# A change to a kernel

A Trainium2 kernel in raw Bass. Each change is traced through the code before it is run; then its result is given, and at the end why.

## The inputs

From the reference program:

~~~python
D_MODEL = 1024
BATCH = 1
SEQ = 512
DEPTH = 1
DEC_BATCH = 8
DEC_SEQ = 1
PAST_LEN = 2048
PAGE_SIZE = 128
H_A = 4
DK_A = 128
DV_A = 128
W_QK_A = H_A * DK_A
W_V_A = H_A * DV_A
C_CONV = 2 * W_QK_A + W_V_A
CONV_W = 4
CHUNK = 64
H_B = 8
HD_B = 64
W_B = H_B * HD_B
MOBA_BLOCK = 256
MOBA_TOPK = 3
Q_BLOCK = 64
ROPE_THETA = 500000.0
ROT_DIM = HD_B // 4
D_FF = 4 * D_MODEL
EPS = 1e-6
SPLIT_SIZES = (C_CONV, W_V_A, H_A, H_A, W_B, W_B, W_B, D_MODEL, D_MODEL)
N_IN = C_CONV + W_V_A + 2 * H_A + 3 * W_B + 2 * D_MODEL
F32 = jnp.float32
kernel_name = 'hybrid_gated_delta_moba_step'
_drawn_inputs = setup_inputs
def setup_inputs(seed: int = 0) -> dict:
    key = jax.random.key(seed)
    keys = jax.random.split(key, 20)
    n_pages = PAST_LEN // PAGE_SIZE
    n_pool = (DEC_BATCH * n_pages * 5) // 4
    def normal(k, shape, scale):
        return jax.random.normal(k, shape, F32) * scale
    def gain(k, shape):
        return 1.0 + normal(k, shape, 0.02)
    perm = jax.random.permutation(keys[4], n_pool)
    page_table = perm[:DEC_BATCH * n_pages].reshape(DEC_BATCH, n_pages).astype(jnp.int32)
    dt = jnp.exp(jax.random.uniform(keys[9], (DEPTH, H_A), F32, math.log(1e-3), math.log(1e-1)))
    return {
        'x_prompt': normal(keys[0], (BATCH, SEQ, D_MODEL), 1.0),
        'x_sample': normal(keys[1], (DEC_BATCH, DEC_SEQ, D_MODEL), 1.0),
        'cache_k': normal(keys[2], (DEPTH, n_pool, PAGE_SIZE, H_B, HD_B), 1.0),
        'cache_v': normal(keys[3], (DEPTH, n_pool, PAGE_SIZE, H_B, HD_B), 1.0),
        'page_table': page_table,
        'state_delta': normal(keys[5], (DEPTH, DEC_BATCH, H_A, DK_A, DV_A), 0.05),
        'state_conv': normal(keys[6], (DEPTH, DEC_BATCH, CONV_W - 1, C_CONV), 1.0),
        'norm1_w': gain(keys[7], (DEPTH, D_MODEL)),
        'w_in': normal(keys[8], (DEPTH, D_MODEL, N_IN), D_MODEL ** -0.5),
        'conv_w': normal(keys[10], (DEPTH, CONV_W, C_CONV), CONV_W ** -0.5),
        'a_log': jnp.log(jax.random.uniform(keys[11], (DEPTH, H_A), F32, 1.0, 16.0)),
        'dt_bias': dt + jnp.log(-jnp.expm1(-dt)),
        'delta_norm_w': gain(keys[12], (DEPTH, DV_A)),
        'w_proj_a': normal(keys[13], (DEPTH, W_V_A, D_MODEL), W_V_A ** -0.5),
        'w_proj_b': normal(keys[14], (DEPTH, W_B, D_MODEL), W_B ** -0.5),
        'w_out': normal(keys[15], (DEPTH, D_MODEL, D_MODEL), D_MODEL ** -0.5),
        'norm2_w': gain(keys[16], (DEPTH, D_MODEL)),
        'w_up': normal(keys[17], (DEPTH, D_MODEL, D_FF), D_MODEL ** -0.5),
        'w_down': normal(keys[18], (DEPTH, D_FF, D_MODEL), D_FF ** -0.5),
        'norm_f_w': gain(keys[19], (D_MODEL,)),
    }
def setup_inputs(seed=0):
    import zlib
    import numpy as np
    out = dict(_drawn_inputs(seed))
    spreads = {}
    factors = {'delta_norm_w': 65.478,
     'norm2_w': 9.353,
     'norm_f_w': 23.397,
     'cache_k': 4.447,
     'cache_v': 4.073}
    for name, (base, spread) in spreads.items():
        noise = np.random.default_rng([zlib.crc32(name.encode()), seed]).standard_normal(out[name].shape)
        drawn = base * np.exp(spread * noise) if base else spread * noise
        out[name] = jnp.asarray(drawn.astype(out[name].dtype))
    for name, factor in factors.items():
        out[name] = (out[name] * factor).astype(out[name].dtype)
    return out
~~~

## The kernel

This version passes the check below. Parts that the changes do not touch are left out, as marked.

~~~python
from contextlib import ExitStack
import numpy as np
import concourse.bass as bass
from concourse import mybir
ALU = mybir.AluOpType
ACT = mybir.ActivationFunctionType
AX = mybir.AxisListType
F32 = mybir.dt.float32
F32R = mybir.dt.float32r
I32 = mybir.dt.int32
U8 = mybir.dt.uint8
P = 128
DM = 1024
SEQ = 512
NS = 8
NT = SEQ + NS
KT = DM // P
# ... lines 18 to 45 left out
U_OUT = U_MERGE + 8
U_MLP = U_OUT + 8
NU = U_MLP + 64
K_ID, K_ONE, K_TRI, K_CAUS, K_LT8, K_ROPE = 0, 128, 256, 384, 512, 576
K_PAGE = K_ROPE + 5 * ROT
K_PICK = K_PAGE + HB
K_N = K_PICK + 4
# ... lines 53 to 93 left out
    for half in range(2):
# ... lines 95 to 138 left out
def hybrid_step(nc, const_f, const_m, x_prompt, x_sample, cache_k, cache_v, page_table, state_delta, state_conv,
# ... lines 140 to 147 left out
    with ExitStack() as ctx:
# ... lines 149 to 162 left out
        yy = at("yy", [P, 4, DM], F32, split_at + 16384 + 16640)
        ht_at = pos[0]
        ht = at("ht", [P, KT, NT])
# ... lines 166 to 170 left out
        cf = at("cf", [P, K_N])
# ... lines 172 to 177 left out
        rstd = at("rstd", [P, 8])
# ... lines 179 to 214 left out
        eps = at("eps", [P, 1])
# ... lines 216 to 266 left out
        mh = at("mh", [P, KT, NT], F32R, r1)
        ml = at("ml", [P, KT, NT], F32R, r1 + 16640)
# ... lines 269 to 271 left out
        sqh = at("sqh", [P, 2, NT], F32, r1 + 33280)
        ssum = at("ssum", [P, NT], F32, r1 + 37440)
        rel = at("rel", [P, 2, NT], F32, r1 + 39520)
        uu = at("uu", [P, 2, NT], F32, r1 + 43680)
        ys = at("ys", [NS, DM], F32, r1 + 61568)
        assert r1 + 82208 <= 229376, r1 + 82208
        ps = ctx.enter_context(nc.psum_tensor("ps", [P, 8 * 512], F32))
        def bank(b, n=512, rows=P):
            return ps[0:rows, b * 512:b * 512 + n]
        def unit_ps(b):
            return ps[:, b * 1024 + 256:b * 1024 + 256 + NT]
        ident, ones = cf[:, K_ID:K_ID + P], cf[:, K_ONE:K_ONE + P]
        def sem(name):
            return ctx.enter_context(nc.semaphore(name))
        def bc(ap, shape):
            return ap.broadcast_to(shape)
        (c_landed, x_landed0, x_landed1, x_landed2, x_landed3, x_landed4, pt_landed, st_landed, stored, stored_kv,
         stored_cs, ht_kept, ht_landed, id_landed, wr_landed, qb_kept, qb_landed, qb_rest) = [sem(n) for n in (
            "c_landed", "x_landed0", "x_landed1", "x_landed2", "x_landed3", "x_landed4", "pt_landed", "st_landed",
            "stored", "stored_kv", "stored_cs", "ht_kept", "ht_landed", "id_landed", "wr_landed", "qb_kept", "qb_landed", "qb_rest")]
# ... lines 292 to 294 left out
        a_own, v_own, g_own = sem("a_own"), sem("v_own"), sem("g_own")
        w_split_hi, w_split_lo, unit_done = sem("w_split_hi"), sem("w_split_lo"), sem("unit_done")
        unit_out = sem("unit_out")
        names = """x_squares eps_set x_roots y_ready y_turned ht_turned ht_out xn_ready xh_out xl_out mq_turned mt_out mts_out vn_out rope_k
            k_prod k_red tap_out conv_out th_out silu_out tm_turned tm_out qk_turned qk_out att_sums att_max att_exp pt_turned
            pt_out att_pv onb_h_out onb_l_out sel_turned pv_done sq_out sq_red gb_sums
            dec_in dec_n dec_t gl_out q_scaled qg_scaled k_scaled k_ready q_turned qt_out qg_turned
            qgt_out ktr_turned kt_out kk_sums an_ready qk_sums qkt_ready eye_in d_ready e_turned e_out lv_q0 lv_q1 lv_q_out0 lv_q_out1
# ... lines 303 to 309 stand in the diff
                z_out2 sm_ms ssr_in z_out3 sm_kq sm_bc sm_dlt sm_oms sel_red bias_ready lg_biased row_sums den_out
                sm_on sm_onl os_ready os_l inv_ready""".split(),
            "scalar": """sig_out sp_out egc_out sm_eg sm_tanh sm_sq ssr_out sm_rows0 sm_rows1 sm_osq tail_out0 tail_out1 tail_out2
                lg_exp own_exp sm_oroot sm_oh os_h""".split(),
            "tensor": """fw_turned scr_turned ba_turned gc_sums sm_sums sm_bcast sm_kv0 sm_kv1 sm_turned tail_turned0
                sm_osum tail_turned1 tail_turned2 sel2_turned bias_sums den_sums ss_sums""".split(),
        }
        once_sem = {engine: sem(f"{engine}_steps") for engine in once}
        once_at = {name: (engine, i) for engine, steps in once.items() for i, name in enumerate(steps)}
# ... lines 319 to 342 left out
        def load_unit(eng, u):
            if u >= 4:
                eng.wait_ge(S_lo, u - 3)
            for half, src in enumerate(w_source(u)):
                eng.dma_start(w_raw[:, u % 4, 4 * half:4 * half + 4, :], src).then_inc(w_landed[u % 4], 16)
        S_hi, S_lo = w_split_hi, w_split_lo
        def split_high(act, u, base=0):
# ... lines 350 to 353 left out
            act.activation(w_high[:, u % 2], w_raw[:, s], ACT.Copy).then_inc(S_hi, 1)
# ... lines 355 to 376 left out
        def turned_half(k, half):
            first = 2048 * (1 - half) + 256 * k
# ... lines 379 to 391 left out
        def _(sp):
            sp.dma_start(cf[:, 0:P], const_f[:, 0:P]).then_inc(id_landed, 16)
# ... lines 394 to 398 left out
            sp.dma_start(cf[:, P:], const_f[:, P:]).then_inc(c_landed, 16)
# ... lines 400 to 406 left out
            sp.dma_start(sc_sample[0, :, 0:2, :], state_conv[0, :, 1:3, :]).then_inc(stored, 16)
# ... lines 408 to 426 left out
            def old_states(*parts):
                for dst, first, last in parts:
                    dst = dst.rearrange("p b h e -> p (b h) e") if last - first > 1 else dst
                    sp.dma_start(dst, state_delta[0, first:last].rearrange("b h d e -> d (b h) e")).then_inc(st_landed, 16)
# ... lines 431 to 454 left out
            for g in range(groups, GROUPS):
                key_group(g)
                if g == groups + 1:
                    sp.wait_ge(S["pt_turned"], NA)
                    sp.wait_ge(S["att_pv"], NA)
                    sp.wait_ge(S["att_turned"], 4)
                    old_states((sts[:, 3], 3, 4), (st[:], 4, 6), (sts7[:], 7, 8))
            page_regs = [sp.alloc_register(f"value_page{i}") for i in range(2)]
            def value_group(b, r):
                turn, part = b % 4, r // 2
                first = 16 * b + 4 * (2 * (r % 2) ^ (turn & 2)) + part
                sp.reg_load(page_regs, pt[0:1, first:first + 5:4])
# ... lines 467 to 477 left out
            for u in range(U_MERGE, U_MLP):
# ... lines 479 to 490 left out
                if u >= U_OUT:
                    j = u - U_OUT
                    sp.wait_ge(S["mix_ready"], j + 1)
                    sp.dma_start(ht[:, j], ht_dram[:, j]).then_inc(ht_landed, 16)
            def load_mlp(i, first, up, down):
                sp.wait_ge(S_lo, first + (U_MLP + i - 3))
                for half in range(2):
                    if i < 8:
                        src = w_up[0][512 * half:512 * half + 512, up(i * P, P)]
                    else:
                        src = w_down[0][down(512 * half, 512), (i - 8) * P:(i - 7) * P]
                    sp.dma_start(w_raw[:, (U_MLP + i) % 4, 4 * half:4 * half + 4, :],
                                 src.rearrange("(k p) m -> p k m", p=P)).then_inc(w_landed[(U_MLP + i) % 4], 16)
            for i in range(16):
                load_mlp(i, 0, lambda at, n: slice(at, at + n), lambda at, n: slice(at, at + n))
# ... lines 506 to 518 stand in the diff
        def _(g):
            g.wait_ge(qb_landed, 16)
            link = Link(g, g_own)
            rope = cf[:, K_ROPE:K_PAGE].rearrange("p (t c) -> p t c", t=5)
            def rotate(x, cos, sin, tmp):
                x1, x2 = x[..., 0:HALF], x[..., HALF:ROT]
                link(g.tensor_tensor(tmp[0], x1, cos, ALU.mult))
                link(g.tensor_tensor(tmp[1], x2, sin, ALU.mult))
                link(g.tensor_tensor(tmp[2], x2, cos, ALU.mult))
                link(g.tensor_tensor(tmp[3], x1, sin, ALU.mult))
                link(g.tensor_tensor(x1, tmp[0], tmp[1], ALU.subtract))
                return g.tensor_tensor(x2, tmp[2], tmp[3], ALU.add)
# ... lines 531 to 547 left out
            def new_row_taps():
# ... lines 549 to 552 left out
                for i in range(CW - 1):
                    link(g.tensor_tensor(xp4[:, :, :, i], xp4[:, :, :, i], bc(wcv[:, :, i:i + 1], [P, 12, NS]), ALU.mult))
                    ins = g.tensor_tensor(cvs[:], cvs[:], xp4[:, :, :, i], ALU.add)
# ... lines 556 to 559 left out
            def new_row_silu():
                g.wait_ge(*done("sm_tanh"))
                link(g.tensor_tensor(xp4[:, :, :, 0], xp4[:, :, :, 0], cvs[:], ALU.mult))
                g.tensor_tensor(cvs[:], cvs[:], xp4[:, :, :, 0], ALU.add).then_inc(S["bd_out"], 1)
# ... lines 564 to 619 left out
            for stage, c in delta_order():
                if stage == "decays" and c >= 2:
                    upper_decays(c)
                if stage == "turn":
# ... lines 624 to 627 left out
                    g.tensor_tensor(vv, vv, wide(beta[:, c]), ALU.mult).then_inc(S["v_scaled"], 1)
# ... lines 629 to 642 left out
            g.wait_ge(unit_done, U_MLP + 2)
            g.wait_ge(st_landed, 16 * 8)
            for i in range(8):
                if i == 4:
                    g.wait_ge(unit_done, U_MLP + 9)
# ... lines 648 to 652 left out
                g.tensor_tensor(state[:, part], state[:, part], outer, ALU.add).then_inc(S["sd_out"], 1)
            g.wait_ge(S["ys_out"], 1)
            g.wait_ge(S["yf_inv"], 2)
            g.tensor_tensor(ys[:], ys[:], bc(rstd[0:NS, 4:5], [NS, DM]), ALU.mult).then_inc(S["ys_done"], 1)
        @block.scalar
        def _(act):
# ... lines 659 to 667 left out
            for i, t in enumerate(TILES):
# ... lines 669 to 673 left out
                A(rstd[0:n, t:t + 1], ss[0:n, t:t + 1], ACT.Sqrt, bias=eps[0:n]).then_inc(S["x_roots"], 1)
# ... lines 675 to 678 left out
            for half in range(2):
                act.wait_ge(S["y_turned"], 3 + 2 * half)
                for i, k in enumerate(SPLIT_ORDER):
                    act.wait_ge(S["xl_out"], KT * half + max(i, 1))
                    A(token_half(xh[:, k], half), turned_half(k, half), ACT.Copy,
                      scale=fw[:, R_N1 + k:R_N1 + k + 1]).then_inc(S["xh_out"], 1)
            split_high(act, 1)
            def kept_raw(i):
# ... lines 687 to 689 left out
                A(ht[:, 4 * part:4 * part + 4, t * P:t * P + n],
                  bank(7).rearrange("p (k c) -> p k c", k=4)[:, :, 0:n], ACT.Copy).then_inc(S["ht_out"], 1)
            def turned_out(m):
# ... lines 693 to 697 left out
                A(dst, src, ACT.Copy).then_inc(S["mt_out"], 1)
                A(mts[:, m * P:(m + 1) * P], bank(6, P, NS), ACT.Copy).then_inc(S["mts_out"], 1)
# ... lines 700 to 762 left out
            def turned_probs(n):
# ... lines 764 to 767 left out
                A(probt[:, n % 2, 0:M], bank(6, M), ACT.Copy).then_inc(S["pt_out"], 1)
# ... lines 769 to 777 left out
            def attention_high(c):
                act.wait_ge(S["att_turned"], c + 1)
                if c == 0:
                    act.wait_ge(stored_kv, 64)
                A(onb_h[:, :, c * P:(c + 1) * P], turn_bank.rearrange("p (t c) -> p t c", t=4),
                  ACT.Copy).then_inc(S["onb_h_out"], 1)
# ... lines 784 to 786 left out
            for n in range(NA):
# ... lines 788 to 814 left out
                if n == 28:
                    act.wait_ge(S["bd_out"], 2)
                    A(sn2[:], cvs[:, 0:8, :].rearrange("p t b -> p (t b)"), ACT.Square).then_inc(*did("sm_sq"))
                if n >= 24 and n % 2 == 0:
# ... lines 819 to 823 left out
                    A(sqc[:].rearrange("p a d -> p (a d)"), tm[:, c, 0:2 * HA * DA], ACT.Square).then_inc(S["sq_out"], 1)
# ... lines 825 to 835 left out
            A(sn2[:], sn2[:], ACT.Sqrt).then_inc(*did("ssr_out"))
# ... lines 837 to 840 left out
            def gate(n):
# ... lines 842 to 847 left out
                A((gate_a if n < 8 else gate_b)[:, n % 8], gate_ps(n), ACT.Tanh, scale=0.5).then_inc(S["gate_out"], 1)
# ... lines 849 to 854 left out
            for i, (stage, c) in enumerate(delta_order()):
# ... lines 856 to 859 left out
                if stage == "decays":
# ... lines 861 to 868 left out
                    A(An[:, p], An[:, p], ACT.Exp, scale=-1.0).then_inc(S["dec_n"], 1)
                    act.wait_ge(S["dec_n"], c + 1)
                    A(glx[:, c, HA:], An[:, p, :, P - 1], ACT.Copy).then_inc(S["gl_out"], 1)
                elif stage == "turn":
                    act.wait_ge(S["q_turned"], c + 1)
                    A(Dm[:, p], X, ACT.Copy).then_inc(S["qt_out"], 1)
                    act.wait_ge(S["ktr_turned"], c + 1)
                    A(Em[:, p], Y, ACT.Copy).then_inc(S["kt_out"], 1)
                elif stage == "products":
                    act.wait_ge(S["qk_sums"], c + 1)
                    A(Dm[:, p], bc(ident.rearrange("p (o t) -> p o t", o=1), [P, HA, P]), ACT.Copy).then_inc(S["eye_in"], 1)
                elif stage == "start":
                    act.wait_ge(S["e_turned"], c + 1)
                    A(Em[:, p], Y, ACT.Copy).then_inc(S["e_out"], 1)
                    act.wait_ge(S["qg_turned"], c + 1)
                    A(qgt[:, p], X, ACT.Copy).then_inc(S["qgt_out"], 1)
                elif stage.startswith("left"):
                    if lv > 1:
                        act.wait_ge(S[f"lv_d{p}"], (LEVELS - 2) * rep + lv - 1)
                        if lv < LEVELS - 1:
                            A(Dm[:, p], Y, ACT.Copy).then_inc(S[f"lv_d_out{p}"], 1)
                        else:
                            A(Dm[0:64, p, :, 0:64], Y[0:64, :, 0:64], ACT.Copy).then_inc(S[f"lv_d_out{p}"], 1)
                    act.wait_ge(S[f"lv_q{p}"], n_lv)
                    if lv < LEVELS - 1:
                        A(sq_[p][:], X, ACT.Copy).then_inc(S[f"lv_q_out{p}"], 1)
                    else:
                        A(sq_[p][0:64, :, 64:P], X[0:64, :, 64:P], ACT.Copy).then_inc(S[f"lv_q_out{p}"], 1)
                elif stage == "inverse_k":
                    act.wait_ge(S["wt_sums"], c + 1)
                    A(Dm[:, p], X, ACT.Copy).then_inc(S["wt_out"], 1)
                elif stage == "new_v":
                    act.wait_ge(S["vn_sums"], c + 1)
                    A(An[:, p], Y, ACT.Copy).then_inc(S["vn_new"], 1)
                elif stage == "new_state":
                    act.wait_ge(S["o_sums"], c + 1)
                    A(sq_[p][:], Y, ACT.Square).then_inc(S["osq_out"], 1)
                elif stage == "normalise":
                    act.wait_ge(S["on_ms"], c + 1)
                    A(on_st[:, p], on_st[:, p], ACT.Sqrt).then_inc(S["on_root"], 1)
                elif stage == "keep_out":
# ... lines 910 to 912 left out
                    A(ona_h[:, :, c * P:(c + 1) * P], An[:, p], ACT.Copy).then_inc(S["ona_h_out"], 1)
                for what, k in filled[i]:
                    if what == "gate" and k % 4 == 3:
                        gate(k // 4)
                    elif what == "sm_rows":
                        act.wait_ge(*done(f"sm_kv{k}"))
                        act.wait_ge(S["k_prod"], 40)
                        A(srow[:, k], bank(6 + k, 512, S_ROWS), ACT.Copy).then_inc(*did(f"sm_rows{k}"))
                    elif what == "sm_osq":
                        act.wait_ge(*done("sm_dlt"))
                        A(sn[:], so[:], ACT.Square).then_inc(*did("sm_osq"))
                    elif what == "sm_oroot":
                        act.wait_ge(*done("sm_oms"))
                        A(sn[:], sn[:], ACT.Sqrt).then_inc(*did("sm_oroot"))
                    elif what == "sm_oh":
                        act.wait_ge(*done("sm_on"))
                        A(ona_h[:, :, SEQ:NT], sn[:].rearrange("p (h b) -> p h b", h=HA), ACT.Copy).then_inc(*did("sm_oh"))
                    elif what == "lg_exp":
                        act.wait_ge(*done("lg_biased"))
                        A(lg[:], lg[:], ACT.Exp, scale=ATT_SCALE).then_inc(*did("lg_exp"))
                        A(own[:], own[:], ACT.Exp, scale=ATT_SCALE).then_inc(*did("own_exp"))
                    elif what == "tail_out":
                        act.wait_ge(*done(f"tail_turned{k}"))
                        act.wait_ge(S["k_prod"], 24)
                        A(cst[:, 512 * k:512 * k + 512], bank(6, 512, 3 + NS), ACT.Copy).then_inc(*did(f"tail_out{k}"))
# ... lines 938 to 942 left out
            act.dma_start(sd_prompt[0, 0].rearrange("h d e -> d h e"), st[:, NCH % 2]).then_inc(stored, 16)
# ... lines 944 to 947 left out
            A(onb_h[:, :, SEQ:NT], s4[:, 0:32].rearrange("p (c b) -> p c b", c=4), ACT.Copy).then_inc(*did("os_h"))
            gate(15)
            for j in range(8):
                split_high(act, U_MERGE + j + 2)
                act.wait_ge(S["mix_ready"], j + 1)
                A(mh[:, j], mx_[:], ACT.Copy, scale=0.5).then_inc(S["mh_out"], 1)
            for j in range(8):
                split_high(act, U_OUT + j + 2)
                act.wait_ge(S["h_out"], j + 1)
                if j >= 2:
                    act.wait_ge(S["ssum_ready"], j - 1)
                A(sqh[:, j % 2], ht[:, j], ACT.Square).then_inc(S["sq2_out"], 1)
                A(xh[:, j], ht[:, j], ACT.Copy, scale=fw[:, R_N2 + j:R_N2 + j + 1]).then_inc(S["hx_h"], 1)
            def mlp(g, last=False):
                for i in range(16):
                    if 1 <= i <= 8:
                        act.wait_ge(S["uu_ready"], g * 8 + i)
                        A(mh[:, i - 1], uu[:, (i - 1) % 2], ACT.Copy).then_inc(S["uh_out"], 1)
                    if not (last and i >= 14):
                        split_high(act, U_MLP + i + 2, g * 16)
                    if i < 8:
                        act.wait_ge(unit_done, g * 16 + (U_MLP + i + 1))
                        A(rel[:, i % 2], unit_ps((U_MLP + i) % 2), ACT.Relu).then_inc(S["rel_out"], 1)
                        act.wait_ge(S["rel_out"], g * 8 + (i + 1))
# ... lines 972 to 981 stand in the diff
            act.wait_ge(S["sd_out"], 8)
# ... lines 983 to 995 stand in the diff
                act.dma_start(y_prompt[0, t * P:(t + 1) * P, :], yy[:, t]).then_inc(stored, 16)
        @block.vector
        def _(v):
            link = Link(v, v_own)
            TT, TS, STT = v.tensor_tensor, v.tensor_scalar, v.scalar_tensor_tensor
            link(v.memset(ba[:], 0.0))
            v.memset(eps[:], EPS).then_inc(S["eps_set"], 1)
            for i, t in enumerate(TILES):
                n = P if t < 4 else NS
                v.wait_ge(S["x_roots"], i + 1)
                link(v.reciprocal(rstd[0:n, t:t + 1], rstd[0:n, t:t + 1]))
                TS(yn[0:n, t, :], xin[0:n, t, :], rstd[0:n, t:t + 1], None, ALU.mult).then_inc(S["y_ready"], 1)
                if i == 1:
                    v.wait_ge(*done("fw_turned"))
                    link(v.tensor_copy(fw[:], ps[:, 1024:1024 + R_N]))
                    TS(fw[:, R_CW:R_NF], fw[:, R_CW:R_NF], 0.5, None, ALU.mult).then_inc(*did("fw_out"))
                    v.wait_ge(*done("fw_out"))
                    v.wait_ge(S["y_turned"], 1)
                    TT(xn[:, 0, 0:KT * NS].rearrange("p (k b) -> p k b", k=KT),
                       ps[:, 0:KT * NS].rearrange("p (k b) -> p k b", k=KT),
                       bc(fw[:, R_N1:R_N1 + KT].rearrange("p (k o) -> p k o", o=1), [P, KT, NS]), ALU.mult)\
# ... lines 1017 to 1019 left out
            TT(xl[:, :, SEQ:NT], xn[:, 0, 0:KT * NS].rearrange("p (k b) -> p k b", k=KT),
               xh[:, :, SEQ:NT].bitcast(F32), ALU.subtract).then_inc(S["xl_out"], 1)
            split_low(v, 0)
            for half in range(2):
                for i, k in enumerate(SPLIT_ORDER):
                    v.wait_ge(S["xh_out"], KT * half + i + 2)
                    STT(token_half(xl[:, k], half), turned_half(k, half), fw[:, R_N1 + k:R_N1 + k + 1],
                        token_half(xh[:, k], half).bitcast(F32), ALU.mult, ALU.subtract).then_inc(S["xl_out"], 1)
# ... lines 1028 to 1087 left out
            for u, (kind, j, _) in enumerate(UNITS1[:U_C]):
# ... lines 1089 to 1109 left out
                if u == 8:
# ... lines 1111 to 1117 left out
                    TS(nbeta[:], beta[:], -1.0, None, ALU.mult).then_inc(*did("gate_ready"))
# ... lines 1119 to 1125 left out
            def normalise_rows(q_t):
                v.wait_ge(S["att_exp"], HB * (q_t + 1))
                if q_t:
                    v.wait_ge(S["att_norm"], q_t)
                link(v.reciprocal(rrs[:], rs[:, HB * q_t:HB * (q_t + 1)]))
                if q_t:
                    v.wait_ge(S["att_turned"], q_t)
                v.wait_ge(S["att_pv"], HB * (q_t + 1))
                TT(att_n[:].rearrange("p (h d) -> p h d", h=HB), rows_bank.rearrange("p (h d) -> p h d", h=HB),
                   bc(rrs[:].rearrange("p (h o) -> p h o", o=1), [P, HB, DB]), ALU.mult).then_inc(S["att_norm"], 1)
# ... lines 1136 to 1146 left out
            for n in range(NA):
# ... lines 1148 to 1169 left out
                if n >= 25 and n % 2:
                    c = (n - 25) // 2
                    v.wait_ge(S["sq_out"], c + 1)
                    v.tensor_reduce(qks[:, c], sqc[:], AX.X, ALU.add).then_inc(S["sq_red"], 1)
# ... lines 1174 to 1178 left out
            TS(sn2[:], bank(4, 64), EPS, None, ALU.add).then_inc(*did("sm_ms"))
            v.wait_ge(S["sq_red"], NCH)
            TS(qks[:], qks[:], EPS, None, ALU.add).then_inc(*did("ssr_in"))
# ... lines 1182 to 1201 left out
            def new_outputs():
                v.wait_ge(*done("sm_turned"))
                turned = ps[:, 6 * 512:8 * 512].rearrange("p (b c) -> p b c", b=NS)
# ... lines 1205 to 1267 left out
            def bias_scores():
                v.wait_ge(*done("bias_sums"))
                TT(lg[:].rearrange("p b h g -> p (b h g)"), lg[:].rearrange("p b h g -> p (b h g)"),
                   ps[:, 6 * 512:8 * 512], ALU.add).then_inc(*did("lg_biased"))
            def sum_rows():
# ... lines 1273 to 1275 left out
                TT(s2[0:NS, :].rearrange("r (b h) -> r b h", b=NS),
                   bc(own[:].rearrange("r (o h) -> r o h", o=1), [NS, NS, HB]),
                   bc(cf[0:NS, K_ID:K_ID + NS].rearrange("r (b o) -> r b o", o=1), [NS, NS, HB]), ALU.mult).then_inc(*did("row_sums"))
# ... lines 1279 to 1289 left out
            def keep_values(b):
                pick = cf[:, K_PICK + b % 4:K_PICK + b % 4 + 1]
                v.wait_ge(S["pv_done"], 8 * (b + 1))
                if b % 4 == 0:
                    if b:
                        v.wait_ge(S["vb_turned"], b // 4)
                    TS(vb[:], bank(6), pick, None, ALU.mult).then_inc(S["vb_masked"], 1)
                else:
                    v.wait_ge(S["vb_masked"], masked(b - 1))
                    STT(vb[:], bank(6), pick, vb[:], ALU.mult, ALU.add).then_inc(S["vb_masked"], 1)
                if b % 4 == 3:
                    v.wait_ge(S["vb_masked"], masked(b))
                    TT(vb[:].rearrange("r (h d) -> r h d", d=DB), vb[:].rearrange("r (h d) -> r h d", d=DB),
                       bc(page_rows.rearrange("r (h o) -> r h o", o=1), [P, HB, DB]), ALU.mult).then_inc(S["vb_masked"], 1)
            filled = delta_fill()
            for i, (stage, c) in enumerate(delta_order()):
# ... lines 1306 to 1351 left out
                elif stage == "normalise":
                    v.wait_ge(S["osq_out"], c + 1)
                    link(v.tensor_reduce(on_st[:, p], sq_[p][:], AX.X, ALU.add))
                    TS(on_st[:, p], on_st[:, p], 1.0 / DA, EPS, ALU.mult, ALU.add).then_inc(S["on_ms"], 1)
# ... lines 1356 to 1405 left out
            v.wait_ge(S["vb_turned"], 2)
# ... lines 1407 to 1422 left out
            v.wait_ge(stored, 32)
            for j in range(8):
# ... lines 1425 to 1428 left out
                link(STT(sga[:], gate_a[:, j], 1.0, unit_ps(b), ALU.add, ALU.mult))
                link(STT(sgb[:], gate_b[:, j], 1.0, unit_ps(b + 1), ALU.add, ALU.mult))
                if j >= 1:
                    v.wait_ge(S["mh_out"], j)
                TT(mx_[:], sga[:], sgb[:], ALU.add).then_inc(S["mix_ready"], 1)
# ... lines 1434 to 1440 left out
            for j in range(8):
                v.wait_ge(unit_done, U_OUT + j + 1)
                v.wait_ge(ht_landed, 16 * (j + 1))
                TT(ht[:, j], out_ps(j), ht[:, j], ALU.add).then_inc(S["h_out"], 1)
                split_low(v, U_OUT + j + 2)
                v.wait_ge(S["sq2_out"], j + 1)
                if j == 0:
                    v.tensor_copy(ssum[:], sqh[:, 0]).then_inc(S["ssum_ready"], 1)
                else:
                    v.wait_ge(S["ssum_ready"], j)
                    TT(ssum[:], ssum[:], sqh[:, j % 2], ALU.add).then_inc(S["ssum_ready"], 1)
                v.wait_ge(S["hx_h"], j + 1)
                STT(xl[:, j], ht[:, j], fw[:, R_N2 + j:R_N2 + j + 1], xh[:, j].bitcast(F32), ALU.mult, ALU.subtract)\
                    .then_inc(S["hx_l"], 1)
            v.wait_ge(*done("ss_sums"))
            link(TS(rb[:], unit_ps(2), 1.0 / DM, EPS, ALU.mult, ALU.add))
            v.reciprocal(rb[:], rb[:]).then_inc(*did("inv_ready"))
            v.wait_ge(*done("inv_ready"))
            def mlp(g, last=False):
                for i in range(16):
                    if 1 <= i <= 8:
                        v.wait_ge(S["uh_out"], g * 8 + i)
                        TT(ml[:, i - 1], uu[:, (i - 1) % 2], mh[:, i - 1].bitcast(F32), ALU.subtract)\
                            .then_inc(S["ul_out"], 1)
# ... lines 1465 to 1478 stand in the diff
                        else:
                            v.wait_ge(S["ssum_ready"], 8 + i - 8)
                            TT(ssum[:], ssum[:], sqh[:, i % 2], ALU.add).then_inc(S["ssum_ready"], 1)
# ... lines 1482 to 1494 stand in the diff
            def turn4(dst_bank, srcs, n=P):
                for i, s in enumerate(srcs):
                    last = tr(bank(dst_bank)[:, i * P:(i + 1) * P], s, ident)
                return last
            pe.wait_ge(id_landed, 16)
            for i, t in enumerate(TILES):
                n = P if t < 4 else NS
                pe.wait_ge(S["y_ready"], i + 1)
                if t == 2:
                    pe.wait_ge(S["xn_ready"], 1)
                for k in range(KT):
                    col = NS * k if t == 4 else 2048 * (1 - t // 2) + 256 * k + P * (t % 2)
                    last = tr(ps[:, col:col + n], yn[0:n, t, k * P:(k + 1) * P], cf[0:n, K_ID:K_ID + n])
                last.then_inc(S["y_turned"], 1)
                if t == 4:
                    pe.wait_ge(wr_landed, 16 * 5)
                    tr(ps[:, 1024:1024 + R_N], wr[:], cf[0:R_N, K_ID:K_ID + R_N]).then_inc(*did("fw_turned"))
            def turn_raw(i):
# ... lines 1513 to 1518 left out
                for k in range(4):
                    last = tr(bank(7)[:, k * P:k * P + n], xin[0:n, t, (4 * part + k) * P:(4 * part + k + 1) * P],
                              cf[0:n, K_ID:K_ID + n])
                last.then_inc(S["ht_turned"], 1)
            def first_unit():
                pe.wait_ge(S["xl_out"], 1 + KT)
                for half, (a, b) in enumerate(((0, 256), (256, NT))):
                    for i, k in enumerate(SPLIT_ORDER):
                        if half:
                            pe.wait_ge(S["xl_out"], 1 + KT + i + 1)
                        for w, x in ((w_high, xh), (w_high, xl), (w_low, xh)):
                            last = mm(mix_ps(0)[:, a:b], w[:, 0, k, :], x[:, k, a:b],
                                      start=(i == 0 and w is w_high and x is xh),
                                      stop=(i == KT - 1 and w is w_low), skip_group_check=True)
                last.then_inc(unit_done, 1)
                pe.wait_ge(c_landed, 16 * 5)
                for t in range(12):
                    last = tr(bank(5)[:, t * 24:(t + 1) * 24], scr[:, t * P:(t + 1) * P], cf[0:24, K_ID:K_ID + 24])
# ... lines 1537 to 1568 left out
            for u, (kind, j, _) in enumerate(UNITS1[:U_C]):
# ... lines 1570 to 1583 left out
                else:
                    product(pe, u, unit_ps(u % 2), xh, xl, before_k=between).then_inc(unit_done, 1)
# ... lines 1586 to 1594 left out
            def quarter_unit(i):
# ... lines 1596 to 1605 left out
                first = 2 * part
# ... lines 1607 to 1646 left out
            def pv_prompt(n):
                q_t, h = divmod(n, HB)
                pe.wait_ge(S["pt_out"], n + 1)
                if h == 0 and q_t:
                    pe.wait_ge(S["att_norm"], q_t)
# ... lines 1652 to 1655 left out
            def turn_rows_out(q_t):
                pe.wait_ge(S["att_norm"], q_t + 1)
                pe.wait_ge(S["pt_out"], min(NA, HB * (q_t + 1) + TURN_AT + 1))
                turn4(6, [att_n[:, t * P:(t + 1) * P] for t in range(4)]).then_inc(S["att_turned"], 1)
            def sum_new_rows():
                pe.wait_ge(*done("sm_sq"))
                pe.wait_ge(S["att_exp"], NA - 1)
                mm(bank(4, 64), ones, sn2[:], start=True, stop=True).then_inc(*did("sm_sums"))
# ... lines 1664 to 1742 left out
            def spread_bias():
                pe.wait_ge(*done("bias_ready"))
                for b in range(NS):
                    last = mm(bank(6 + b // 4)[:, (b % 4) * P:(b % 4 + 1) * P], bc(ident[0:NS, b:b + 1], [NS, P]),
                              bc(sel[:].rearrange("b (n o) -> b n o", o=1), [NS, 64, 2]), start=True, stop=True,
                              skip_group_check=True)
                last.then_inc(*did("bias_sums"))
            def sum_weights():
# ... lines 1751 to 1753 left out
                mm(bank(7, 128)[:, 64:128], cf[0:NS, K_ONE:K_ONE + P], s2[0:NS, :], start=True, stop=True,
                   skip_group_check=True).then_inc(*did("den_sums"))
            def turn_values(q):
# ... lines 1757 to 1762 left out
                last.then_inc(S["vb_turned"], 1)
            def value_round(n):
# ... lines 1765 to 1767 left out
                elif part == 0:
                    pe.wait_ge(S["vb_masked"], masked(b - 1))
# ... lines 1770 to 1797 left out
            for i, (stage, c) in enumerate(delta_order()):
# ... lines 1799 to 1863 left out
                elif stage == "new_v":
                    pe.wait_ge(S["wt_out"], c + 1)
                    pe.wait_ge(S["v_scaled"], c + 1)
# ... lines 1867 to 1922 left out
            for j in range(8):
# ... lines 1924 to 1929 left out
                product(pe, u, unit_ps(b), ona_h, ona_l, range(4))
                product(pe, u, unit_ps(b + 1), onb_h, onb_l, range(4, 8)).then_inc(unit_done, 1)
            for j in range(8):
                u = U_OUT + j
                pe.wait_ge(S_lo, u + 1)
                if j >= 4:
                    pe.wait_ge(S["h_out"], j - 1)
# ... lines 1937 to 1940 left out
            def mlp(g):
                for i in range(16):
                    u = U_MLP + i
                    pe.wait_ge(S_lo, g * 16 + (u + 1))
                    if i < 2 or i >= 10:
                        pe.wait_ge(S["h_out"], g * 8 + (7 + i if i < 2 else 8 + i - 9))
# ... lines 1947 to 1952 left out
                    product(pe, u, unit_ps(u % 2), rh, rl, before_k=wait_u).then_inc(unit_done, 1)
                    if i == 0 and isinstance(g, int):
                        pe.wait_ge(S["ssum_ready"], 8)
                        for a, b in ((0, 256), (256, NT)):
                            last = mm(unit_ps(2)[:, a:b], ones, ssum[:, a:b], start=True, stop=True)
                        last.then_inc(*did("ss_sums"))
            mlp(0)
            with pe.Fori(1, 4) as g:
                mlp(g)
            def turn_rows(t, first, ks):
                n = P if t < 4 else NS
# ... lines 1964 to 1985 stand in the diff
_OUTS = [(1, SEQ, DM), (NS, 1, DM), (1, 1, SEQ, HB, DB), (1, 1, SEQ, HB, DB), (1, 1, HA, DA, DA),
         (1, 1, CW - 1, CC), (1, NS, 1, HB, DB), (1, NS, 1, HB, DB), (1, NS, HA, DA, DA), (1, NS, CW - 1, CC)]
def kernel(**inputs):
    import concourse.bacc as _bacc
    from concourse.bass_utils import run_bass_kernel_spmd as _run
    nc = _bacc.Bacc("TRN2", target_bir_lowering=False, num_devices=1)
    const_f, const_m = constants()
    arrays, args = {}, []
# ... lines 1994 to 1998 left out
    for i, shape in enumerate(_OUTS):
# ... lines 2000 to 2003 left out
~~~

## The check

Each version is built for the chip and then run in the instruction-level simulator with its race detector on. The run must end, and the outputs must be finite and agree with the reference within bounds. A version can fail by a data race, a semaphore race, a deadlock, NaN or inf, wrong values, a read of memory that it has not written, or a refusal by the build. The simulator fills memory that was never written with NaN and refuses most reads of bytes that still belong to an earlier tile.

## Change 1, to the kernel above

~~~diff
--- before.py
+++ after.py
@@ -303,7 +303,7 @@
             lv_e0 lv_e1 lv_e_out0 lv_e_out1 lv_d0 lv_d1 lv_d_out0 lv_d_out1 wt_sums wt_out vn_sums vn_new o_sums s_sums s_out osq_out on_ms on_root
             on_ready on_turned on_gated ona_h_out ona_l_out bd_out sd_out gate_out mix_ready
             mh_out ml_out h_out sq2_out ssum_ready hx_h hx_l rel_out relsq_out uu_ready uh_out ul_out yt_turned
-            hw_out yf_sums yf_root yf_inv ys_out ys_done y_act y_dve v_scaled vb_masked vb_turned att_norm att_turned""".split()
+            hw_out h_half sq_half yf_sums yf_root yf_inv ys_out ys_done y_act y_dve v_scaled vb_masked vb_turned att_norm att_turned""".split()
         S = {n: sem(n) for n in names}
         once = {
             "vector": """fw_out scr_out masks_out rope_q ba_out sp_in gate_ready gc_out own_out z_out0 z_out1
@@ -506,13 +506,14 @@
             with sp.Fori(1, 4) as g:
                 for i in range(16):
                     load_mlp(i, g * 16, lambda at, n: bass.ds(g * 1024 + at, n), lambda at, n: bass.ds(g * 1024 + at, n))
-            sp.wait_ge(S["y_dve"], 1)
-            sp.dma_start(y_prompt[0, 3 * P:4 * P, :], yy[:, 3]).then_inc(stored, 16)
-            sp.wait_ge(S["ys_done"], 1)
-            sp.dma_start(y_sample.rearrange("b s d -> (b s) d"), ys[:]).then_inc(stored, 16)
-            sp.wait_ge(S["y_dve"], 2)
-            sp.dma_start(y_prompt[0, P:2 * P, :], yy[:, 1]).then_inc(stored, 16)
-            sp.wait_ge(stored, 16 * 8)
+            for i, (t, half) in enumerate(((3, 0), (3, 512), (1, 0), (1, 512))):
+                sp.wait_ge(S["y_dve"], i + 1)
+                sp.dma_start(y_prompt[0, t * P:(t + 1) * P, half:half + 512], yy[:, t, half:half + 512])\
+                    .then_inc(stored, 16)
+                if i == 1:
+                    sp.wait_ge(S["ys_done"], 1)
+                    sp.dma_start(y_sample.rearrange("b s d -> (b s) d"), ys[:]).then_inc(stored, 16)
+            sp.wait_ge(stored, 16 * 10)
             sp.wait_ge(stored_kv, 16 * 4)
             sp.wait_ge(stored_cs, 16 * 2)
         @block.gpsimd
@@ -972,10 +973,16 @@
                         A(rel[:, i % 2], rel[:, i % 2], ACT.Square).then_inc(S["relsq_out"], 1)
                     if last and i >= 8:
                         j = i - 8
-                        act.wait_ge(S["h_out"], 8 + 3 * 8 + j + 1)
                         if j >= 2:
                             act.wait_ge(S["ssum_ready"], 8 + j - 1)
-                        A(sqh[:, j % 2], ht[:, j], ACT.Square).then_inc(S["sq2_out"], 1)
+                        if j == 7:
+                            act.wait_ge(S["h_half"], 1)
+                            A(sqh[:, 1, 0:256], ht[:, 7, 0:256], ACT.Square).then_inc(S["sq_half"], 1)
+                            act.wait_ge(S["h_out"], 8 + 4 * 8)
+                            A(sqh[:, 1, 256:NT], ht[:, 7, 256:NT], ACT.Square).then_inc(S["sq2_out"], 1)
+                        else:
+                            act.wait_ge(S["h_out"], 8 + 3 * 8 + j + 1)
+                            A(sqh[:, j % 2], ht[:, j], ACT.Square).then_inc(S["sq2_out"], 1)
                         A(hw[:, j], ht[:, j], ACT.Copy, scale=fw[:, R_NF + j:R_NF + j + 1]).then_inc(S["hw_out"], 1)
             with act.Fori(0, 3) as g:
                 mlp(g)
@@ -983,13 +990,11 @@
             act.dma_start(sd_sample[0].rearrange("b h d e -> d (b h) e"), state[:]).then_inc(stored, 16)
             A(rstd[:, 5:6], eps[:], ACT.Sqrt)
             mlp(3, True)
-            act.wait_ge(S["yt_turned"], 1)
-            A(ys[:], ps[0:NS, 2048:2048 + DM], ACT.Copy).then_inc(S["ys_out"], 1)
             act.wait_ge(S["yf_sums"], 1)
-            A(rstd[:, 0:4], ps[:, 0:4], ACT.Sqrt, bias=eps[:], scale=1.0 / DM).then_inc(S["yf_root"], 1)
-            A(rstd[0:NS, 4:5], ps[0:NS, 4:5], ACT.Sqrt, bias=eps[0:NS], scale=1.0 / DM).then_inc(S["yf_root"], 1)
+            A(rstd[:, 0:4], ps[:, 1024:1028], ACT.Sqrt, bias=eps[:], scale=1.0 / DM).then_inc(S["yf_root"], 1)
+            A(rstd[0:NS, 4:5], ps[0:NS, 1028:1029], ACT.Sqrt, bias=eps[0:NS], scale=1.0 / DM).then_inc(S["yf_root"], 1)
             act.wait_ge(S["yf_inv"], 2)
-            for i, (t, turned, first) in enumerate(((0, 3, 1024), (2, 4, 2048))):
+            for i, (t, turned, first) in enumerate(((0, 4, 0), (2, 5, 2048))):
                 act.wait_ge(S["yt_turned"], turned)
                 A(yy[:, t], ps[:, first:first + DM], ACT.Copy, scale=rstd[:, t:t + 1]).then_inc(S["y_act"], 1)
                 act.wait_ge(S["y_act"], i + 1)
@@ -1465,14 +1470,20 @@
                     if i >= 8:
                         j = i - 8
                         v.wait_ge(unit_done, g * 16 + (U_MLP + i + 1))
-                        TT(ht[:, j], unit_ps((U_MLP + i) % 2), ht[:, j], ALU.add).then_inc(S["h_out"], 1)
+                        if last and j == 7:
+                            TT(ht[:, 7, 0:256], unit_ps((U_MLP + i) % 2)[:, 0:256], ht[:, 7, 0:256], ALU.add)\
+                                .then_inc(S["h_half"], 1)
+                            TT(ht[:, 7, 256:NT], unit_ps((U_MLP + i) % 2)[:, 256:NT], ht[:, 7, 256:NT], ALU.add)\
+                                .then_inc(S["h_out"], 1)
+                        else:
+                            TT(ht[:, j], unit_ps((U_MLP + i) % 2), ht[:, j], ALU.add).then_inc(S["h_out"], 1)
                     if not (last and i >= 14):
                         split_low(v, U_MLP + i + 2, g * 16)
                     if i < 8:
                         v.wait_ge(S["relsq_out"], g * 8 + (i + 1))
                         TT(uu[:, i % 2], rel[:, i % 2], rb[:], ALU.mult).then_inc(S["uu_ready"], 1)
                         v.wait_ge(S["uu_ready"], g * 8 + (i + 1))
-                    if last and i >= 8:
+                    if last and 8 <= i < 15:
                         v.wait_ge(S["sq2_out"], 8 + i - 7)
                         if i == 8:
                             v.tensor_copy(ssum[:], sqh[:, 0]).then_inc(S["ssum_ready"], 1)
@@ -1482,13 +1493,19 @@
             with v.Fori(0, 3) as g:
                 mlp(g)
             mlp(3, True)
+            v.wait_ge(S["yt_turned"], 1)
+            v.tensor_copy(ys[:, 0:7 * P], ps[0:NS, 2048:2048 + 7 * P])
+            v.wait_ge(S["yt_turned"], 3)
+            v.tensor_copy(ys[:, 7 * P:], ps[0:NS, 2048 + 7 * P:2048 + DM]).then_inc(S["ys_out"], 1)
             v.wait_ge(S["yf_root"], 2)
             v.reciprocal(rstd[:, 0:4], rstd[:, 0:4]).then_inc(S["yf_inv"], 1)
             v.reciprocal(rstd[0:NS, 4:5], rstd[0:NS, 4:5]).then_inc(S["yf_inv"], 1)
             v.wait_ge(S["yf_inv"], 2)
-            for t, turned, first in ((3, 2, 3072), (1, 5, 0)):
+            for t, turned, first in ((3, 2, 3072), (1, 6, 1024)):
                 v.wait_ge(S["yt_turned"], turned)
-                TS(yy[:, t], ps[:, first:first + DM], rstd[:, t:t + 1], None, ALU.mult).then_inc(S["y_dve"], 1)
+                for half in (0, 512):
+                    TS(yy[:, t, half:half + 512], ps[:, first + half:first + half + 512], rstd[:, t:t + 1], None, ALU.mult)\
+                        .then_inc(S["y_dve"], 1)
         @block.tensor
         def _(pe):
             mm, tr = pe.matmul, pe.transpose
@@ -1964,22 +1981,32 @@
                 for k in ks:
                     last = tr(ps[0:n, first + k * P:first + (k + 1) * P], hw[:, k, t * P:t * P + n], ident)
                 return last
+            def sum_squares(tiles, squares, first):
+                for t in tiles:
+                    n = P if t < 4 else NS
+                    last = mm(ps[0:n, 1024 + t:1025 + t], squares[:, t * P:t * P + n], cf[:, K_ONE:K_ONE + 1],
+                              start=first, stop=not first, skip_group_check=True)
+                return last
             pe.wait_ge(S["hw_out"], 7)
-            for t, first in ((4, 2048), (3, 3072), (0, 1024)):
-                turn_rows(t, first, range(7))
+            turn_rows(4, 2048, range(7)).then_inc(S["yt_turned"], 1)
+            pe.wait_ge(S["ssum_ready"], 15)
+            pe.wait_ge(S["h_out"], 8 + 4 * 8 - 1)
+            sum_squares(range(5), ssum, True)
+            turn_rows(3, 3072, range(4))
+            pe.wait_ge(S["sq_half"], 1)
+            sum_squares((0, 1), sqh[:, 1], False)
+            turn_rows(3, 3072, range(4, 7))
+            pe.wait_ge(S["sq2_out"], 16)
+            sum_squares((2, 3, 4), sqh[:, 1], False).then_inc(S["yf_sums"], 1)
+            turn_rows(0, 0, range(4))
             pe.wait_ge(S["hw_out"], 8)
-            for t, first in ((4, 2048), (3, 3072), (0, 1024)):
-                turn_rows(t, first, (7,)).then_inc(S["yt_turned"], 1)
-            pe.wait_ge(S["ssum_ready"], 16)
-            for t in range(5):
-                n = P if t < 4 else NS
-                last = mm(ps[0:n, t:t + 1], ssum[:, t * P:t * P + n], cf[:, K_ONE:K_ONE + 1],
-                          start=True, stop=True, skip_group_check=True)
-            last.then_inc(S["yf_sums"], 1)
+            turn_rows(3, 3072, (7,)).then_inc(S["yt_turned"], 1)
+            turn_rows(4, 2048, (7,)).then_inc(S["yt_turned"], 1)
+            turn_rows(0, 0, range(4, KT)).then_inc(S["yt_turned"], 1)
             pe.wait_ge(S["ys_out"], 1)
             turn_rows(2, 2048, range(KT)).then_inc(S["yt_turned"], 1)
             pe.wait_ge(S["yf_root"], 2)
-            turn_rows(1, 0, range(KT)).then_inc(S["yt_turned"], 1)
+            turn_rows(1, 1024, range(KT)).then_inc(S["yt_turned"], 1)
 _INS = ["x_prompt", "x_sample", "cache_k", "cache_v", "page_table", "state_delta", "state_conv", "norm1_w", "w_in",
         "conv_w", "a_log", "dt_bias", "delta_norm_w", "w_proj_a", "w_proj_b", "w_out", "norm2_w", "w_up", "w_down",
         "norm_f_w"]
~~~

### Trace

1. Hunks in order.
 - Names: adds semaphores `h_half` and `sq_half`.
 - SP tail: y rows for tiles 3 and 1 stored in halves, `y_dve` 1 to 4, `stored` target 16*10.
 - ACT `mlp`: for the last j = 7, the Square is split at column 256 into `sqh[:, 1]`.
 - ACT tail: the `ys` copy is removed; roots read `ps[:, 1024:1028]` and `ps[0:NS, 1028:1029]`; tile 0 comes from column 0, and the `yt_turned` targets become 4 and 5.
 - Vector `mlp`: the last `ht[:, 7]` add is split, and the `ssum` add for j = 7 is dropped.
 - Vector tail: `ys` is copied in two parts, tile 1 comes from column 1024, and output is scaled in halves.
 - PE tail: new `sum_squares` into columns 1024..1028, with transposes interleaved.

2. Which banks are busy at the tail? `unit_ps(0)` is columns 256..775 (banks 0, 1), and `unit_ps(1)` is 1280..1799 (banks 2, 3). The earlier tail turned tile 0 into 1024..1919 after only `hw_out` 7, before unit 15 had to be consumed. Since that version passes, unit 15 lies in banks 0, 1 and unit 14 in banks 2, 3. This is consistent with the earlier sums going to column 0 only after `ssum_ready` 16.

3. Is bank 2 free when the first sums are written? `h_out` gets 8 from the output stage and 8 per MLP group, so 40 in all. PE waits for `8 + 4 * 8 - 1` = 39, which is the j = 6 add, the last reader of unit 14. The wait frees banks 2 and 3.

4. Are the operands of the sums ready? `ssum_ready` is 8 on entry to the last group and gains one for each of j = 0..6, giving 15. PE waits for 15, and vector writes `ssum` no more, because the guard is now `8 <= i < 15`. For j = 7, ACT waits for `ssum_ready` 14, so `sqh[:, 1]` from j = 5 has been consumed. `sq_half` 1 covers columns 0..255, read for tiles 0 and 1. `sq2_out` reaches 8 + 8 = 16 for columns 256..519, read for tiles 2, 3 and 4. The inputs are ordered.

5. Does the split add signal correctly? `h_half` is raised once, in the Python-level `mlp(3, True)`, and ACT waits for 1. `h_out` still gets exactly one increment at j = 7, to 40. No count drifts.

6. Does accumulation across the two passes of `sum_squares` hold? The call is `mm(ps[0:n, 1024 + t:1025 + t], ..., start=first, stop=not first)`. The first pass runs `for t in tiles` over 0..4, all with start True, and all five columns lie in bank 2 (1024..1535). The Trainium skill's PSUM page states that a starting matmul clears written bits, not data, over the whole 2 KiB bank in every 32-partition quadrant it writes, and that a later non-starting matmul overwrites where the bit is clear.
 - t = 0: column 1024 is written on 128 partitions, and its bits are set in four quadrants.
 - t = 1: bits of bank 2 in all four quadrants are cleared, column 1024's included; column 1025's are set.
 - t = 2: column 1025's bits are cleared, and 1026's are set.
 - t = 3: column 1026's bits are cleared, and 1027's are set.
 - t = 4: n = 8, so only quadrant 0 is cleared; column 1027 loses its bit there, and column 1028 gains one in quadrant 0.

7. The second pass has start False. For t = 0, column 1024 has no bits set, so the matmul overwrites the sum of j = 0..6 with the sum of j = 7 alone. Column 1025 at t = 1 goes the same way, and so does column 1026 at t = 2. For t = 3, partitions 0..31 are overwritten while 32..127 add. For t = 4, column 1028 has its bit and adds correctly. Could anything set the lost bits in between? The intervening `turn_rows(3, 3072, ...)` calls write banks 6 and 7 only, so nothing restores them.

8. What follows in the outputs? `rstd[:, 0:3]` is built as the root of `sum / DM + EPS` from one block of 128 features instead of 1024, a sum about one eighth as large. Its reciprocal is about 2.8 times too large. `yy` for tiles 0, 1 and 2, and for rows 0..31 of tile 3, is scaled by it. The numbers stay finite because the j = 7 squares are positive.

9. Does each `yt_turned` target match its producer? Increments run: 1 = tile 4, k 0..6; 2 = tile 3 complete; 3 = tile 4, k 7; 4 = tile 0; 5 = tile 2; 6 = tile 1. Vector waits 1, 3, 2 and 6, and ACT waits 4 and 5. All agree.

10. Can the first `ys` copy meet PE in a bank? It reads columns 2048..2943, banks 4 and 5, once `yt_turned` is 1. PE writes column 2944 onward of bank 5 after `hw_out` 8. That follows from `h_out` 40, which vector raises before the copy, so no wait orders the copy against that transpose. Columns are disjoint, but the bank and quadrant 0 are shared. By the skill's formulas the 896-element copy takes roughly 1.06 µs, and ACT's Square of 264 plus Copy of 520 about 1.0 µs, before semaphore delay and one earlier transpose. An overlap is possible but marginal; it stays open as a bank hazard.

11. Other bank reuse. Tile 0 goes to banks 0, 1 after `sq2_out` 16, which follows `h_out` 40 and so vector's last read of unit 15. Tile 2 goes to banks 4, 5 after `ys_out`, raised by the later of the two in-order vector copies. Tile 1 goes to banks 2, 3 after `yf_root` 2, when both roots have been read. Each of these has its wait.

12. Could the tail hang? Vector needs `yt_turned` 3 before `ys_out`; PE produces 3 before waiting on `ys_out`. ACT needs `yf_sums`, issued before PE's `hw_out` 8 wait, and ACT raises `hw_out` 8 inside `mlp` first. There is no cycle. `stored` gains exactly two stores for its two extra sixteens.

13. Ranking: the cleared bits in bank 2 corrupt the final norm on every schedule. The bank 5 overlap in step 10 depends on timing or on how the check judges disjoint columns. The expected result is a run that ends with finite but wrong prompt outputs in tiles 0 to 2 and part of tile 3; a bank-conflict report is the second possibility.

Verdict before the run: it gives wrong values (chance of passing: 4 in 100).

### Result

The version failed with a data race.

~~~text
PsumBankConflict: PSUM bank conflict (core 0): PE WRITE(ps) and the earlier DVE READ(ps) both use PSUM bank 5, partitions 0-31, and nothing orders them: the earlier instruction is DVE instruction #716 and engine PE is only synchronized with DVE instructions through #715.
Prior Instruction I-5847 : DVE TensorCopy wait:S[yt_turned]>=1 out=[dt.float32@ys_163_set:[[1024, 8], [1, 896]]] in=[dt.float32@ps_set+2048:[[4096, 8], [1, 896]]] 
Current Instruction I-12716 :  PE Matmult out=[dt.float32@ps_set+2944:[[4096, 8], [1, 128]]] in=[dt.float32@cf_62_set:[[668, 128], [1, 128]], dt.float32@hw_54_set+4152:[[4160, 128], [1, 8]]] start_tensor_calc=True stop_tensor_calc=True is_transpose=True tile_size=(128, 32) tile_position=(0, 0)  update:S[yt_turned]++1
~~~

## Trying a fix

Step 10: DVE #716, the unsignalled `ys[:, 0:7 * P]` copy, reads bank 5; PE writes column 2944 there, synchronized only through #715. The copy must signal PE. Steps 6 and 7 hold too: `start=first` clears bank 2 for every tile, so only tile 0 may start.

~~~diff
--- before.py
+++ after.py
@@ -653,5 +653,5 @@
                 link(g.tensor_tensor(outer, outer, bc(kq[:, part, 0:1], [P, HA, DA]), ALU.mult))
                 g.tensor_tensor(state[:, part], state[:, part], outer, ALU.add).then_inc(S["sd_out"], 1)
-            g.wait_ge(S["ys_out"], 1)
+            g.wait_ge(S["ys_out"], 2)
             g.wait_ge(S["yf_inv"], 2)
             g.tensor_tensor(ys[:], ys[:], bc(rstd[0:NS, 4:5], [NS, DM]), ALU.mult).then_inc(S["ys_done"], 1)
@@ -1495,5 +1495,5 @@
             mlp(3, True)
             v.wait_ge(S["yt_turned"], 1)
-            v.tensor_copy(ys[:, 0:7 * P], ps[0:NS, 2048:2048 + 7 * P])
+            v.tensor_copy(ys[:, 0:7 * P], ps[0:NS, 2048:2048 + 7 * P]).then_inc(S["ys_out"], 1)
             v.wait_ge(S["yt_turned"], 3)
             v.tensor_copy(ys[:, 7 * P:], ps[0:NS, 2048 + 7 * P:2048 + DM]).then_inc(S["ys_out"], 1)
@@ -1986,5 +1986,5 @@
                     n = P if t < 4 else NS
                     last = mm(ps[0:n, 1024 + t:1025 + t], squares[:, t * P:t * P + n], cf[:, K_ONE:K_ONE + 1],
-                              start=first, stop=not first, skip_group_check=True)
+                              start=first and t == 0, stop=not first, skip_group_check=True)
                 return last
             pe.wait_ge(S["hw_out"], 7)
@@ -2002,7 +2002,8 @@
             pe.wait_ge(S["hw_out"], 8)
             turn_rows(3, 3072, (7,)).then_inc(S["yt_turned"], 1)
+            pe.wait_ge(S["ys_out"], 1)
             turn_rows(4, 2048, (7,)).then_inc(S["yt_turned"], 1)
             turn_rows(0, 0, range(4, KT)).then_inc(S["yt_turned"], 1)
-            pe.wait_ge(S["ys_out"], 1)
+            pe.wait_ge(S["ys_out"], 2)
             turn_rows(2, 2048, range(KT)).then_inc(S["yt_turned"], 1)
             pe.wait_ge(S["yf_root"], 2)
~~~

The first copy raises `ys_out` to 1 before PE reuses bank 5; the second raises it to 2 for tile 2 and the Pool multiply. The first copy needs only `yt_turned` 1, so no cycle forms. Tile 0's start clears bank 2 in all quadrants, so the other columns overwrite first and add second. The main risk is an SBUF overlap of `ys` hidden by left-out lines, or another bank pair that the first report masked. Chance of passing: 88 in 100.

The patched version passed the check.

The run confirms the `ys_out` handshake together with the bank 2 edit; it did not test either alone, and the patched version was not run on a chip. The patch cures the pair, giving up the overlap of the first copy with tile 4's k = 7 transpose. Two words were too strong. "must signal PE": a transpose into free bank 3 would also do. "clears bank 2 for every tile": tile 4 clears quadrant 0 alone.

## Why change 1 failed

The deciding rule, in the message and the Trainium skill's PSUM page, is that two engines need an order per bank and quadrant, whatever the columns. Before the change, ACT's one copy waited for the k = 7 transpose of tile 4, and PE returned to banks 4 and 5 after `ys_out`.

A chip could be harmed: the PSUM page gives an error status and wrong read data for overlapping accesses. Whether these two overlap depends on timing (not run).

The trace in hindsight. Step 10 found the exact pair and the missing wait, then called the overlap "possible but marginal; it stays open as a bank hazard", weighing 1.06 µs against 1.0 µs. That assumed the detector needs overlap in time. The check states a race detector, and for its report it is enough that nothing orders the two accesses. Having written "no wait orders the copy against that transpose", the step had its finding.

Step 13 then put wrong values first as certain on every schedule. Values are compared only if the run ends; an unordered pair stops it at the PE transpose, before any output is compared.

Steps 6 to 8, on cleared bits in bank 2, follow from the PSUM page, and nothing contradicts them; their effect on the failing version's outputs is not run. The patched version does not have that fault: tile 0's `ssum` matmul is the one start in bank 2 until both passes are done, so no later start clears a partial sum's bits.

To carry over. Two engines' accesses to one PSUM bank and quadrant need an order between them; disjoint columns or estimated timing do not give one. When a change splits a PSUM copy so that it starts before the last transpose into its banks, look for the wait between the copy and each remaining PE write to a bank and quadrant that it reads.
